# A change to a kernel

A Trainium2 kernel in Tile for eight cores. Each change is traced through the code before it is run; then its result is given, and at the end why.

## The reference

~~~python
import jax, jax.numpy as jnp
from jax import lax
import numpy as np
D_MODEL = 1024
BATCH = 1
SEQ = 512
DEPTH = 2
N_META = 16
EXPAND = 2
D_INNER = EXPAND * D_MODEL
N_A = DEPTH // 2
N_B = DEPTH - N_A
GLA_HEADS = 4
GLA_DK_TOTAL = D_INNER // 2
GLA_HEAD_K = GLA_DK_TOTAL // GLA_HEADS
GLA_HEAD_V = D_INNER // GLA_HEADS
GLA_GATE_RANK = 16
GLA_GATE_NORMALIZER = 16.0
GLA_CHUNK = 16
GLA_IN_COLS = 2 * GLA_DK_TOTAL + D_INNER + GLA_GATE_RANK + D_INNER
FOX_HEADS = 16
FOX_HEAD_DIM = D_INNER // FOX_HEADS
FOX_BLOCK = 128
FOX_IN_COLS = 2 * D_INNER
KV_COLS = 2 * D_INNER + FOX_HEADS
RMS_EPS = 1e-6
NEG_INF = -1e30
kernel_name = "gla_fox_yoco_meta_hybrid"
def rmsnorm(x, g):
    xf = x.astype(jnp.float32)
    y = xf * lax.rsqrt(jnp.mean(xf * xf, axis=-1, keepdims=True) + RMS_EPS)
    return (y * g.astype(jnp.float32)).astype(x.dtype)
def gla_chunked(q, k, v, log_a):
    B, L, H, dk = q.shape
    dv = v.shape[-1]
    n_chunks = L // GLA_CHUNK
    def to_chunks(t):
        return t.reshape(B, n_chunks, GLA_CHUNK, H, t.shape[-1]).transpose(1, 0, 3, 2, 4)
    qc, kc, vc, gc = to_chunks(q), to_chunks(k), to_chunks(v), to_chunks(log_a.astype(jnp.float32))
    causal = jnp.tril(jnp.ones((GLA_CHUNK, GLA_CHUNK), dtype=bool))
    def step(S, inp):
        qn, kn, vn, gn = inp
        b = jnp.cumsum(gn, axis=-2)
        b_last = b[..., -1:, :]
        q_dec = qn * jnp.exp(b)
        k_inv = kn * jnp.exp(-b)
        k_rem = kn * jnp.exp(b_last - b)
        attn = jnp.where(causal, jnp.einsum('bhik,bhjk->bhij', q_dec, k_inv), 0.0)
        o = jnp.einsum('bhij,bhjv->bhiv', attn, vn) + jnp.einsum('bhik,bhkv->bhiv', q_dec, S)
        S = jnp.exp(b_last[..., 0, :])[..., None] * S + jnp.einsum('bhjk,bhjv->bhkv', k_rem, vn)
        return S, o
    S0 = jnp.zeros((B, H, dk, dv), jnp.float32)
    _, o = lax.scan(step, S0, (qc, kc, vc, gc))
    return o.transpose(1, 0, 3, 2, 4).reshape(B, L, H, dv).astype(v.dtype)
def gla_layer(h, norm_g, w_in, w_gate_up, b_gate, head_norm_g, w_out):
    B, L, _ = h.shape
    proj = rmsnorm(h, norm_g) @ w_in
    o1 = GLA_DK_TOTAL
    o2 = 2 * GLA_DK_TOTAL
    o3 = o2 + D_INNER
    o4 = o3 + GLA_GATE_RANK
    q, k, v, g_low, r = jnp.split(proj, [o1, o2, o3, o4], axis=-1)
    log_a = jax.nn.log_sigmoid((g_low @ w_gate_up + b_gate).astype(jnp.float32)) / GLA_GATE_NORMALIZER
    q = q.reshape(B, L, GLA_HEADS, GLA_HEAD_K) * (GLA_HEAD_K ** -0.5)
    k = k.reshape(B, L, GLA_HEADS, GLA_HEAD_K)
    v = v.reshape(B, L, GLA_HEADS, GLA_HEAD_V)
    log_a = log_a.reshape(B, L, GLA_HEADS, GLA_HEAD_K)
    o = gla_chunked(q, k, v, log_a)
    o = rmsnorm(o, head_norm_g).reshape(B, L, D_INNER)
    return h + (o * jax.nn.silu(r)) @ w_out
def fox_shared_kv(h, kv_norm_g, w_kv, b_forget):
    B, L, _ = h.shape
    proj = rmsnorm(h, kv_norm_g) @ w_kv
    k, v, f_logit = jnp.split(proj, [D_INNER, 2 * D_INNER], axis=-1)
    k = k.reshape(B, L, FOX_HEADS, FOX_HEAD_DIM).transpose(0, 2, 1, 3)
    v = v.reshape(B, L, FOX_HEADS, FOX_HEAD_DIM).transpose(0, 2, 1, 3)
    log_f = jax.nn.log_sigmoid((f_logit + b_forget).astype(jnp.float32))
    cum = jnp.cumsum(log_f, axis=1).transpose(0, 2, 1)
    return k, v, cum
def fox_layer(h, norm_g, w_in, w_out, k, v, cum):
    B, L, _ = h.shape
    q, r = jnp.split(rmsnorm(h, norm_g) @ w_in, 2, axis=-1)
    q = q.reshape(B, L, FOX_HEADS, FOX_HEAD_DIM).transpose(0, 2, 1, 3) * (FOX_HEAD_DIM ** -0.5)
    bounds = [0, N_META] + list(range(N_META + FOX_BLOCK, L + 1, FOX_BLOCK))
    outs = []
    for start, end in zip(bounds[:-1], bounds[1:]):
        s = jnp.einsum('bhqd,bhkd->bhqk', q[:, :, start:end], k[:, :, :end]).astype(jnp.float32)
        s = s + cum[:, :, start:end, None] - cum[:, :, None, :end]
        causal = jnp.arange(start, end)[:, None] >= jnp.arange(end)[None, :]
        p = jax.nn.softmax(jnp.where(causal, s, NEG_INF), axis=-1)
        outs.append(jnp.einsum('bhqk,bhkd->bhqd', p.astype(v.dtype), v[:, :, :end]))
    o = jnp.concatenate(outs, axis=2).transpose(0, 2, 1, 3).reshape(B, L, D_INNER)
    return h + (o * jax.nn.silu(r)) @ w_out
def setup_float32(seed: int = 0) -> dict:
    key = jax.random.key(0)
    ks = jax.random.split(key, 16)
    f32 = jnp.float32
    nrm = lambda k, shape, scale: jax.random.normal(k, shape, f32) * scale
    return {
        "x": nrm(ks[0], (BATCH, SEQ, D_MODEL), 1.0),
        "meta_tokens": nrm(ks[1], (N_META, D_MODEL), 1.0),
        "norm_g": 1.0 + nrm(ks[2], (DEPTH, D_MODEL), 0.02),
        "gla_w_in": nrm(ks[3], (N_A, D_MODEL, GLA_IN_COLS), D_MODEL ** -0.5),
        "gla_w_gate_up": nrm(ks[4], (N_A, GLA_GATE_RANK, GLA_DK_TOTAL), GLA_GATE_RANK ** -0.5),
        "gla_b_gate": nrm(ks[5], (N_A, GLA_DK_TOTAL), 0.02),
        "gla_head_norm_g": 1.0 + nrm(ks[6], (N_A, GLA_HEAD_V), 0.02),
        "gla_w_out": nrm(ks[7], (N_A, D_INNER, D_MODEL), 0.5 * D_INNER ** -0.5),
        "kv_norm_g": 1.0 + nrm(ks[8], (D_MODEL,), 0.02),
        "fox_w_kv": nrm(ks[9], (D_MODEL, KV_COLS), D_MODEL ** -0.5),
        "fox_b_forget": nrm(ks[10], (FOX_HEADS,), 0.02),
        "fox_w_in": nrm(ks[11], (N_B, D_MODEL, FOX_IN_COLS), D_MODEL ** -0.5),
        "fox_w_out": nrm(ks[12], (N_B, D_INNER, D_MODEL), 0.5 * D_INNER ** -0.5),
        "final_norm_g": 1.0 + nrm(ks[13], (D_MODEL,), 0.02),
    }
def reference_float32(x, meta_tokens, norm_g, gla_w_in, gla_w_gate_up, gla_b_gate, gla_head_norm_g,
              gla_w_out, kv_norm_g, fox_w_kv, fox_b_forget, fox_w_in, fox_w_out, final_norm_g):
    B = x.shape[0]
    meta = jnp.broadcast_to(meta_tokens[None].astype(x.dtype), (B, N_META, D_MODEL))
    h = jnp.concatenate([meta, x], axis=1)
    k_sh = v_sh = cum_sh = None
    for layer in range(DEPTH):
        if layer < N_A:
            h = gla_layer(h, norm_g[layer], gla_w_in[layer], gla_w_gate_up[layer], gla_b_gate[layer],
                          gla_head_norm_g[layer], gla_w_out[layer])
        else:
            if layer == N_A:
                k_sh, v_sh, cum_sh = fox_shared_kv(h, kv_norm_g, fox_w_kv, fox_b_forget)
            j = layer - N_A
            h = fox_layer(h, norm_g[layer], fox_w_in[j], fox_w_out[j], k_sh, v_sh, cum_sh)
    h = rmsnorm(h, final_norm_g)
    return h[:, N_META:]
_drawn_inputs = setup_float32
def setup_float32(seed=0):
    import zlib
    import numpy as np
    out = dict(_drawn_inputs(seed))
    spreads = {}
    factors = {'norm_g': 4.274,
     'gla_b_gate': 8.0,
     'gla_head_norm_g': 8.0,
     'kv_norm_g': 8.0,
     'fox_b_forget': 8.0,
     'final_norm_g': 2.746}
    for name, (base, spread) in spreads.items():
        noise = np.random.default_rng([zlib.crc32(name.encode()), seed]).standard_normal(out[name].shape)
        drawn = base * np.exp(spread * noise) if base else spread * noise
        out[name] = __import__('jax').numpy.asarray(drawn.astype(out[name].dtype))
    for name, factor in factors.items():
        out[name] = (out[name] * factor).astype(out[name].dtype)
    return out
def setup_inputs():
    return {k: jnp.asarray(v).astype(jnp.bfloat16) for k, v in setup_float32(0).items()}
def reference(**inputs):
    out = reference_float32(**{k: v.astype(jnp.float32) for k, v in inputs.items()})
    return jax.tree.map(lambda v: v.astype(jnp.bfloat16), out)
~~~

## The kernel

This version passes the check below. Parts that the changes do not touch are left out, as marked.

~~~python
from contextlib import ExitStack
import numpy as np
import ml_dtypes
import concourse.bass as bass
import concourse.tile as tile
from concourse import mybir
ACT = mybir.ActivationFunctionType
ALU = mybir.AluOpType
BF = mybir.dt.bfloat16
F16 = mybir.dt.float16
F32 = mybir.dt.float32
U16 = mybir.dt.uint16
L = 528
HALF = 264
N = 88
M = 11
EPS = 1e-6
ALL8 = ("core_a", "core_b", "hbm")
HEAD4 = ("core_a", "core_b")
def input_shard_spec():
    return {
        "gla_w_gate_up": (None, None, HEAD4),
        "gla_b_gate": (None, HEAD4),
        "gla_w_out": (None, HEAD4, None),
        "fox_b_forget": (ALL8,),
        "fox_w_out": (None, ALL8, None),
    }
QI, QD, QL32, QL64 = 0, N, 2 * N, 2 * N + 32
KD, KL64, KL32 = 2 * N + 56, 3 * N + 56, 3 * N + 120
ETOT = 3 * N + 152
# ... lines 31 to 47 left out
def _pack(parts, dt):
    off, cols, o = {}, [], 0
    for k, v in parts.items():
        off[k] = (o, v.shape[1])
        o += v.shape[1]
        cols.append(v)
    return off, np.concatenate(cols, 1).astype(dt)
def _consts16():
    te, trem = _tables()
    a = np.arange(N)
    tri = (np.arange(128)[:, None] <= a[None, :]).astype(np.float64)
    return _pack({"te": te, "trem": trem, "id": np.eye(128), "tri": tri}, np.float16)
def _constsbf():
    neg = np.where(np.arange(N)[None, :] > np.arange(128)[:, None], 1e30, 0.0)
    return np.concatenate([np.eye(128), neg], 1).astype(ml_dtypes.bfloat16)
def _half_table():
    t = np.zeros((2, 128, N + 1))
    a = np.arange(N)
    t[1, a, a] = 1.0
    t[0, a[16:], a[16:]] = 1.0
    t[0, N + np.arange(16), np.arange(16)] = 1.0
    t[1, :, N] = 1.0
    return t.reshape(256, N + 1).astype(np.float16)
def _own_table():
    t = np.zeros((8, 128, 2 * M))
    m = np.arange(M)
    for c in range(8):
        t[c, c * M + m, m] = 1.0
        t[c, N + m, M + m] = 1.0
    return t.reshape(1024, 2 * M).astype(ml_dtypes.bfloat16)
def _sel_table():
    t = np.zeros((128, 2 * N))
    p = np.arange(N)
    t[8 + p % 8, p] = 1.0
    t[p[:, None], N + p[None, :]] = p[:, None] // 8 == p[None, :] // 8
    return t.astype(ml_dtypes.bfloat16)
class Plan:
    HOP = 0.17
    def __init__(self, arrivals, resources, fill):
        self.fill = fill
        self.window = 0.25
        self.lean = {"ACT": 0.0, "DVE": 0.0, "POOL": 0.0}
        self.free = {}
        self.time = dict(arrivals)
        self.res = {k: [0.0] * n for k, n in resources.items()}
        self.chains = []
    def add(self, gen, prio, after=0.0):
        self.chains.append([list(prio), gen, after, None, next(gen), (after, None)])
    def start(self, chain):
        engs, durs, deps, acq, rel, sig = chain[4]
        low = 0.0
        base, on = chain[5] if "^" in deps else chain[2:4]
        for d in deps:
            if d == "^":
                continue
            if d.lstrip("?") not in self.time:
                return None
            if d[0] == "?":
                continue
            low = max(low, self.time[d] + self.HOP)
        need = {}
        for a in acq:
            need[a] = need.get(a, 0) + 1
        for a, n in need.items():
            if len(self.res[a]) < n:
                return None
            low = max(low, sorted(self.res[a])[n - 1] + self.HOP)
        best = None
        for eng, dur in zip(engs, durs):
            t = base + (self.HOP if on not in (None, eng) else 0.03 if eng == "PE" else 0.12)
            t = max(t, self.free.get(eng, 0.0), low)
            cost = t + dur + (self.lean[eng] if len(engs) > 1 else 0.0)
            if best is None or cost < best[0]:
                best = (cost, t, eng, dur)
        return best[1:]
    def run(self):
        while self.chains:
            cand = [(self.start(c), i) for i, c in enumerate(self.chains)]
            cand = [(x, i) for x, i in cand if x is not None]
            assert cand, [c[4] for c in self.chains]
            first = min(x[0] for x, i in cand)
            (t, eng, dur), i = min(((x, i) for x, i in cand if x[0] <= first + self.window),
                                   key=lambda x: (self.chains[x[1]][0][0], x[0][0]))
            c = self.chains[i]
            engs, durs, deps, acq, rel, sig = c[4]
            if eng == "PE":
                self.fill(t - self.free.get(eng, 0.0))
            end = t + dur
            self.free[eng] = end
            for a in acq:
                self.res[a].sort()
                self.res[a].pop(0)
            for a in rel:
                a, _, lag = a.partition("@")
                self.res[a].append(end + float(lag or 0))
            for a in sig:
                a, _, lag = a.partition("@")
                self.time[a] = end + float(lag or 0)
            if "^" not in deps:
                c[5] = (c[2], c[3])
            if "^" not in deps or end >= c[2]:
                c[2], c[3] = end, eng
            if len(c[0]) > 1:
                c[0].pop(0)
            try:
                c[4] = c[1].send(eng)
            except StopIteration:
                self.chains.pop(i)
def step(eng, dur, deps="", acq="", rel="", sig=""):
    durs = dur if isinstance(dur, tuple) else (dur,)
    return eng.split("/"), durs, deps.split(), acq.split(), rel.split(), sig.split()
ORDER = []
AFTER = []
SLACK = (0.25, 0.0)
def pe(cols):
    return cols / 1950.0
def kernel(tc, ins, outs):
    nc = tc.nc
    out = outs[0]
    V, S, T, G = nc.vector, nc.scalar, nc.tensor, nc.gpsimd
# ... lines 168 to 174 left out
    with ExitStack() as ctx:
        P = ctx.enter_context(tc.sbuf_pool(name="persist", bufs=1))
        W = ctx.enter_context(tc.sbuf_pool(name="work", bufs=2))
        PS = ctx.enter_context(tc.psum_pool(name="ps", bufs=1))
        def bank(shape, dt=F32):
            return PS.tile(shape, dt, tag="mm", name="mm", bufs=7)
# ... lines 181 to 184 left out
        def q_sync(dst, src):
            nc.sync.dma_start(out=dst, in_=src)
        def wload(dst, src):
            nc.sync.dma_start(out=dst, in_=src.rearrange("(k p) c -> p k c", p=128))
        xt = [P.tile([N + 16, 1024], BF, name="x0"), P.tile([N, 1024], BF, name="x1"), P.tile([N, 1024], BF, name="x2")]
# ... lines 190 to 193 left out
        wk = P.tile([128, 8, 256], BF, name="wk", tag="wk")
        wq = P.tile([128, 8, 256], BF, name="wq", tag="wq")
        wv = P.tile([128, 8, 512], BF, name="wv", tag="wv")
        wr = P.tile([128, 8, 512], BF, name="wr", tag="wr")
        wg = P.tile([128, 8, 16], BF, name="wg")
        rows1 = P.tile([16, 128], BF, name="rows1")
        rows = P.tile([20, 128], BF, name="rows")
        kbf = P.tile([128, 128 + N], BF, name="kbf")
        hsel = P.tile([128, N + 1], F16, name="hsel")
        k16 = P.tile([128, c16.shape[1]], F16, name="k16")
        wup = P.tile([17, 256], BF, name="wup")
        S.dma_start(out=rows1[:], in_=ins["norm_g"][:, :].flatten().rearrange("(k p) -> k p", p=128))
        S.dma_start(out=wup[0:16, :], in_=ins["gla_w_gate_up"][0, :, :])
        S.dma_start(out=wg[:], in_=gw[0, :, 4096:4112].rearrange("(k p) c -> p k c", p=128))
        G.dma_start(out=kbf[:], in_=dbf[:, :])
        G.dma_start(out=wup[16:17, :], in_=ins["gla_b_gate"][:, :])
        q_sync(hsel[:], dhalf[bass.ds(half * 128, 128), :])
        q_sync(xt[1][:], xin[0, bass.ds(half * 264 + 72, N), :])
        wload(wk[:], gw[0, :, bass.ds(head * 256 + 1024, 256)])
        q_sync(xt[2][:], xin[0, bass.ds(half * 264 + 160, N), :])
        wload(wv[:, :, 0:256], gw[0, :, bass.ds(head * 512 + 2048, 256)])
        q_sync(k16[:], d16[:, :])
        wload(wv[:, :, 256:512], gw[0, :, bass.ds(head * 512 + 2304, 256)])
        G.dma_start(out=rows[0:8, :], in_=ins["kv_norm_g"][:].rearrange("(k p) -> k p", p=128))
        G.dma_start(out=rows[8:16, :], in_=ins["final_norm_g"][:].rearrange("(k p) -> k p", p=128))
        G.dma_start(out=rows[16:20, :], in_=ins["gla_head_norm_g"][:, :].flatten().rearrange("(k p) -> k p", p=128))
        wload(wq[:], gw[0, :, bass.ds(head * 256, 256)])
        wload(wr[:, 0:4], gw[0, 0:512, bass.ds(head * 512 + 4112, 512)])
        wload(wr[:, 4:8], gw[0, 512:1024, bass.ds(head * 512 + 4112, 512)])
        voff = cid * 256
        kvw, fw = ins["fox_w_kv"], ins["fox_w_in"]
        w2 = dict((nm, P.tile([128, 8, 256], BF, name="w2" + nm)) for nm in "kq")
        wload(w2["k"][:], kvw[:, bass.ds(voff, 256)])
        wload(w2["q"][:], fw[0, :, bass.ds(voff, 256)])
        w2["v"] = P.tile([128, 8, 258], BF, name="w2v")
        bf_row = P.tile([1, 2], BF, name="bf_row")
        q_sync(bf_row[:], ins["fox_b_forget"][:].rearrange("(o c) -> o c", o=1))
        wo1 = P.tile([128, 4, 1024], BF, name="wo1")
        nc.sync.dma_start(out=wo1[:], in_=ins["gla_w_out"][0, :, :].rearrange("(k p) c -> p k c", p=128))
        wload(w2["v"][:, :, 0:256], kvw[:, bass.ds(voff + 2048, 256)])
        with nc.allow_non_contiguous_dma(reason="two forget columns"):
            wload(w2["v"][:, :, 256:258], kvw[:, bass.ds(cid * 2 + 4096, 2)])
        xo = []
        osel = P.tile([128, 2 * M], BF, name="osel")
        ksel = P.tile([N, 2 * N], BF, name="ksel")
        wo2 = []
        def late_loads():
            yield step("SP", 2.4, "rs21", sig="xo@2.0 ksel@2.2")
            for j in range(2):
                xo.append(P.tile([N + M, 1024], BF, name="xo%d" % j, tag="xo%d" % j))
            xo.append(P.tile([N + M, 1024], BF, name="xo2"))
# ... lines 245 to 253 left out
            w = w2["r"] = P.tile([128, 8, 256], BF, name="w2r")
            wload(w[:], fw[0, :, bass.ds(voff + 2048, 256)])
            yield step("SP", 1.6, "rb00 rb01 rb10 rb11 rb20 rb21", sig="wo2@2.0")
            w = P.tile([128, 2, 1024], BF, name="wo2", tag="wo2")
            wo2.append(w)
            nc.sync.dma_start(out=w[:], in_=ins["fox_w_out"][0, :, :].rearrange("(k p) c -> p k c", p=128))
        def c16v(name, n=None, m=None):
            o, w = o16[name]
            return k16[0:(n or 128), o:o + (m or w)]
        id16 = c16v("id")
        idb = kbf[:, 0:128]
        negm = kbf[:, 128:128 + N]
        ones_bf = P.tile([128, 128], BF, name="ones_bf")
        V.memset(ones_bf[:], 1.0)
        warm = P.tile([128, 256], BF, name="warm")
        V.memset(warm[:], 1.0)
        ones_row = P.tile([1, 128], BF, name="ones_row")
        V.memset(ones_row[:], 1.0)
        epsc = P.tile([128, 1], F32, name="epsc")
        V.memset(epsc[:], EPS)
        epsy = P.tile([128, 1], F32, name="epsy")
        V.memset(epsy[:], EPS / 4096.0)
        wps = PS.tile([128, 512], F32, name="wps")
        def fill(gap):
            cols = int((gap - 0.1) * 1500)
            while cols >= 128:
                c = min(cols, 256)
                T.matmul(wps[:, 0:c], ones_bf[:], warm[:, 0:c], start=True, stop=True)
                cols -= c
        fill(1.3)
        gains = P.tile([128, 36], F32, name="gains")
# ... lines 285 to 287 left out
        ghead = P.tile([128, 4], F32, name="ghead")
        sflag = P.tile([128, 1], F32, name="sflag")
        V.tensor_copy(sflag[:], hsel[:, N:N + 1])
        ktl = []
        gtl = []
        for b in range(3):
            t = P.tile([128, 2, 5, N], BF, name="ktd%d" % b)
            G.memset(t[:], 0.0)
            ktl.append(t)
            t = P.tile([128, N], F16, name="gtx%d" % b)
            V.memset(t[:], 1.0)
            gtl.append(t)
        KT = P.tile([128, 2, L], F16, name="KT")
        QT = P.tile([128, 2, L], F16, name="QT")
        SR = P.tile([128, 2, L], F16, name="SR")
        xv = P.tile([128, 5, 8, N], F16, name="xv", tag="wv")
        XV = [xv[:, t] for t in range(5)] + [P.tile([128, 8, N], F16, name="xv5", tag="xw0")[:]]
        V2 = [P.tile([N, 256], F16, name="V2_%d" % t) for t in range(6)]
        FL = [P.tile([N, 2, 2], F16, name="FL%d" % t) for t in range(6)]
        CB = P.tile([128, 2, L], F32, name="CB", tag="wq")
        h1 = [P.tile([128, 2 * M, 8], F16, name="h1_%d" % j) for j in range(3)]
        rs1 = [P.tile([128, 8, 64], F16, name="rs1_%d" % i) for i in range(2)]
        rs2 = [P.tile([128, 8, 64], F16, name="rs2_%d" % i) for i in range(2)]
        ra = [P.tile([128, 8, 8 * M], F16, name="ra%d" % j) for j in range(3)]
        rb = [P.tile([128, 2, 8, 8, M], F16, name="rb%d" % j) for j in range(3)]
        rc = [P.tile([128, 8, 8 * M], F16, name="rc%d" % t) for t in range(6)]
        rd = [P.tile([N, 8, 128], BF, name="rd%d" % t) for t in range(6)]
        shared = [t[:] for t in rs1 + rs2 + ra + rb + rc + rd]
        cc = ctx.enter_context(
            tc.collective(replica_groups=[list(range(8))], shared_outs=shared, sems=25))
        def send(dst, src, sem, **kw):
            n = cc.remote_dma_broadcast_einops(dst, src, remote_sem=cc.sems[sem], **kw)
            cc.wait_inc(cc.sems[sem], n, acquire=[dst])
        def evac(eng, dst, src, scale=None):
            if eng == "ACT":
                if scale is None:
                    S.copy(dst, src)
                else:
                    S.activation(dst, src, ACT.Copy, scale=scale)
            elif scale is None:
                V.tensor_copy(dst, src)
            else:
                V.tensor_scalar_mul(dst, src, scale)
        def on(e):
            return G if e == "POOL" else V
        def rstd_from(dst, src, n, inv, eps=None):
            S.activation(dst, src, ACT.Ln, bias=epsc[0:n, :] if eps is None else eps, scale=inv)
            S.activation(dst, dst, ACT.Exp, bias=0.0, scale=-0.5)
        def silu(dst, rp, shape, width, sig, gain=None):
            yield step("DVE", 0.07 + width * 1.04e-3, acq="sil", rel="ps")
            rcl = W.tile([128] + shape, F16, name="sil_r")
# ... lines 339 to 341 left out
            e = W.tile([128] + shape, F32, name="sil_e")
# ... lines 343 to 346 left out
            sg = W.tile([128] + shape, F16, name="sil_s")
# ... lines 348 to 356 left out
        B = [dict() for _ in range(3)]
        def more_gains():
            yield step("PE", 0.12, "rows", acq="ps")
            gps2 = bank([128, 20], BF)
            T.transpose(gps2[:], rows[:], idb[0:20, 0:20])
            yield step("DVE", 0.18, rel="ps", sig="gains")
            V.tensor_copy(gains[:, 16:36], gps2[:])
            V.tensor_scalar_mul(ghead[:], gains[:, 32:36], 1.0 / 64.0)
        bfb = P.tile([N, 2], F32, name="bfb")
        def bias():
            yield step("PE", 0.1, "bfr", acq="ps")
            bp = bank([N, 2])
            T.matmul(bp[:], ones_row[:, 0:N], bf_row[:], start=True, stop=True)
            yield step("DVE", 0.07, rel="ps", sig="bfb")
            V.tensor_copy(bfb[:], bp[:])
        pick = [("hsel", hsel[0:N + 16, 0:N]), ("kbf", idb[0:N, 0:N])]
        def prep0(b):
# ... lines 374 to 382 left out
            xw = d["xw"] = P.tile([128, 8, N], F16, name="xw%d" % b, tag="xw%d" % b)
# ... lines 384 to 391 left out
        def norm0(b):
            d = B[b]
            n = N if b else N + 16
            junk = W.tile([n, 1024], BF, name="junk", tag="z")
            rs = P.tile([n, 1], F32, name="xrs%d" % b)
            rq = P.tile([n, 1], F32, name="xrq%d" % b)
# ... lines 398 to 405 left out
            dg = P.tile([n, N], F16, name="dg%d" % b)
# ... lines 407 to 411 left out
            rn = d["rn"] = P.tile([128, N], F16, name="rn%d" % b)
            evac(e, rn[:], bp[:])
            e = yield step("DVE/POOL", (0.46, 1.5), "xw%d" % b, sig="xn%d" % b)
            d["xn"] = P.tile([128, 8, N], F16, name="xn%d" % b)
            on(e).tensor_mul(d["xn"][:], d["xw"][:], rn[:].unsqueeze(1).broadcast_to([128, 8, N]))
        def prep(b):
            d = B[b]
            rows_n = N
            junk = W.tile([N + 16, 1024], BF, name="junk", tag="z")
            rs = P.tile([N, 1], F32, name="xrs%d" % b)
            rq = P.tile([N, 1], F32, name="xrq%d" % b)
# ... lines 423 to 430 left out
            dg = P.tile([N, N], F16, name="dg%d" % b)
            V.tensor_scalar_mul(dg[:], idb[0:N, 0:N], rs[:])
            xn = P.tile([128, 8, N], F16, name="xn%d" % b)
# ... lines 434 to 445 left out
        def gate(b):
# ... lines 447 to 463 left out
            ab = P.tile([N, 256], F32, name="ab%d" % b)
# ... lines 465 to 470 left out
            la = P.tile([N, 256], F16, name="la%d" % b)
            V.scalar_tensor_tensor(la[:], lg[:], 0.0, ab[:], op0=ALU.min, op1=ALU.subtract)
            d["la"] = la
        def kk(b):
# ... lines 475 to 482 left out
            ks = P.tile([128, 2, N], F16, name="ks%d" % b)
# ... lines 484 to 488 left out
        def vv(b):
# ... lines 490 to 498 left out
            vt = W.tile([128, 4, N], F16, name="vt", tag="u")
# ... lines 500 to 505 left out
            vs = P.tile([N, 512], F16, name="vs%d" % b)
            evac(e, vs[:], vq[:])
            d["vs"] = vs
        def rem(b):
# ... lines 510 to 522 left out
            ers = W.tile([N, 256], F32, name="ers")
            S.activation(ers[:], er[:], ACT.Exp)
            yield step("DVE", 0.34, rel="ps ers", sig="kr%d" % b)
            kr = P.tile([N, 256], F16, name="kr%d" % b)
# ... lines 527 to 529 left out
            dec = P.tile([128, 2], F32, name="dec%d" % b)
            S.activation(dec[:], dps[:], ACT.Exp)
            d["dec"] = dec
        def state(b):
# ... lines 534 to 540 left out
            st = P.tile([128, 2, 512], F16, name="st%d" % b)
# ... lines 542 to 550 left out
        def handoff(i):
            yield step("POOL", 0.1, "st2%d" % i, sig="rs1%d@0.85" % i)
            send(rs1[i][:], B[2]["st"][:, i, :].rearrange("p (r f) -> p r f", f=64), i, rearrange="R p S f -> S p R f")
            s2 = P.tile([128, 1024], F16, name="s2_%d" % i, tag="xo%d" % i)[:, 0:512].rearrange("p (h s f) -> p h s f", h=4, s=2)
            ev = rs1[i][:].rearrange("p (h s) f -> p h s f", s=2)[:, :, 0, :]
            for s in range(2):
                e = yield step("ACT/DVE", (0.32, 0.14), "rs1%d" % i + " ^" * s)
                evac(e, s2[:, :, s, :], ev)
            yield step("POOL", 0.1, sig="rs2%d@0.85" % i)
            send(rs2[i][:], s2.rearrange("p h s f -> p (h s) f"), 20 + i, rearrange="R p S f -> S p R f")
        def carry(b):
            yield step("DVE", 0.13, "dec%d" % (b - 1) + (" sc1" if b == 2 else ""), sig="sc%d" % b)
            sc = P.tile([128, 2], F32, name="sc%d" % b)
            if b == 1:
                V.tensor_scalar_mul(sc[:], B[0]["dec"][:], sflag[:])
            else:
                V.tensor_mul(sc[:], B[1]["sc"][:], B[1]["dec"][:])
            B[b]["sc"] = sc
        def qq(b):
            d = B[b]
            yield step("PE", pe(16 * N), "xn%d wq" % b, acq="ps")
            qp = bank([128, 2, N])
            for c in range(2):
                for k in range(8):
                    T.matmul(qp[:, c, :], wq[:, k, c * 128:(c + 1) * 128], d["xn"][:, k, :], start=k == 0, stop=k == 7)
            e = yield step("ACT/DVE", (0.2, 0.25), rel="ps", sig="q%d" % b)
            q = P.tile([128, 2, N], F16, name="qs%d" % b)
            evac(e, q[:], qp[:])
            d["q"] = q
        def ee(b):
            d = B[b]
            yield step("PE", pe(2 * ETOT), "la%d k16" % b, acq="ps ps")
            es = P.tile([128, 2, ETOT], F32, name="es%d" % b)
# ... lines 584 to 593 left out
        def lv(b):
            d = B[b]
            e = yield step("DVE/POOL", (0.6, 1.15), "q%d es%d ks%d" % (b, b, b), sig="lv%d" % b)
            q, ks, es, kt, E = d["q"], d["ks"], d["es"], ktl[b], on(e)
            d["ql32"] = P.tile([128, 2, 32], BF, name="ql32_%d" % b)
            d["ql64"] = P.tile([128, 2, 24], BF, name="ql64_%d" % b)
            E.tensor_mul(d["ql64"][:], q[:, :, 64:N], es[:, :, QL64:QL64 + 24])
            E.tensor_mul(d["ql32"][:], q[:, :, 32:64], es[:, :, QL32:QL32 + 32])
            E.tensor_mul(kt[:, :, 3, 0:64], ks[:, :, 0:64], es[:, :, KL64:KL64 + 64])
            E.tensor_mul(kt[:, :, 4, 0:32], ks[:, :, 0:32], es[:, :, KL32:KL32 + 32])
        def qix(b):
            d = B[b]
            e = yield step("DVE/POOL", (0.26, 0.45), "q%d es%d" % (b, b), sig="qi%d" % b)
            qi = P.tile([128, 2, N], F16, name="qi%d" % b)
            qx = P.tile([128, 2, N], F16, name="qx%d" % b)
            d["qi"], d["qx"] = qi, qx
            on(e).tensor_mul(qi[:], d["q"][:], d["es"][:, :, QI:QI + N])
            e = yield step("DVE/POOL", (0.26, 0.45), "sc%d" % b if b else "", sig="qx%d" % b)
            sc = d["sc"][:].unsqueeze(2).broadcast_to([128, 2, N]) if b else sflag[:].unsqueeze(1).broadcast_to([128, 2, N])
            on(e).tensor_mul(qx[:], qi[:], sc)
        def aa(b):
# ... lines 615 to 618 left out
            qd = P.tile([128, 2, N], BF, name="qd%d" % b)
# ... lines 620 to 625 left out
            for s, (a, z) in enumerate(ends):
# ... lines 627 to 632 left out
                for lt, rt in terms:
                    for i in range(2):
                        cnt += 1
                        T.matmul(ap[:, a:z], lt[:, i, :], rt[:, i, :], start=cnt == 1, stop=cnt == 2 * len(terms))
            yield step("DVE", 0.16, rel="ps", sig="at%d" % b)
            at = P.tile([N, N], F16, name="at%d" % b)
            V.tensor_mul(at[:], ap[:], c16v("tri", N))
            d["at"] = at
        def rr(b):
            d = B[b]
            yield step("PE", pe(16 * N), "xn%d wr0 wr1 ?gains" % b, acq="ps")
            rp = bank([128, 4, N])
            for c in range(4):
                if c == 2:
                    yield step("PE", pe(16 * N))
                for k in range(8):
                    T.matmul(rp[:, c, :], wr[:, k, c * 128:(c + 1) * 128], d["xn"][:, k, :], start=k == 0, stop=k == 7)
            sr = P.tile([128, 4, N], F16, name="sr%d" % b)
            d["sr"] = sr
            yield from silu(sr[:], rp[:], [4, N], 4 * N, "sr%d" % b, ghead[:].unsqueeze(2).broadcast_to([128, 4, N]))
        def orms(b):
            d = B[b]
            yield step("ACT", 0.36, "u%d" % b, rel="ps", sig="sq%d" % b)
            sq = W.tile([128, 4, N], BF, name="sq")
# ... lines 657 to 662 left out
            rs = d["rs"] = P.tile([128, N], F32, name="ors%d" % b)
# ... lines 664 to 666 left out
        def oy(b):
# ... lines 668 to 680 left out
            u = W.tile([128, 4, N], F16, name="u", tag="u")
            V.tensor_mul(u[:], op[:], d["sr"][:])
            yield step("PE", pe(16 * N), "wo1", acq="ps ya")
            ys = []
            def ymm(hf):
                y = bank([128, 4, N])
                for k in range(4):
                    for c in range(4):
                        kc = (hf * 4 + k) * 128
                        T.matmul(y[:, k, :], wo1[:, c, kc:kc + 128], u[:, c, :], start=c == 0, stop=c == 3)
                ys.append(y)
            ymm(0)
            yield step("PE", pe(16 * N), acq="ps")
            ymm(1)
            ya = W.tile([128, N, 8], F16, name="ya", tag="ya", bufs=3)
# ... lines 696 to 700 left out
        def tok_major(y):
            return y[:].rearrange("p k n -> p n k")
        XR = {}
        XB = []
        def resid(j):
            yield step("PE", 0.2, "xo", acq="ps")
            xp = bank([128, 2 * M, 8])
            for k in range(8):
                T.matmul(xp[:, :, k], xo[j][:, k * 128:(k + 1) * 128], osel[0:N + M, :], start=True, stop=True)
            e = yield step("ACT/DVE", (0.2, 0.25), rel="ps", sig="xr%d" % j)
            XR[j] = P.tile([128, 2 * M, 8], BF, name="xr%d" % j)
            evac(e, XR[j][:], xp[:])
        def rms_steps(h, m, out):
            yield step("ACT", 0.2, rel="")
            sq = W.tile([128, 2 * M, 8], BF, name="hsq", bufs=4)
            S.activation(sq[:, 0:m, :], h, ACT.Square)
            yield step("PE", 0.2, acq="ps")
            sp = bank([128, m])
            for k in range(8):
                T.matmul(sp[:], ones_bf[:], sq[:, 0:m, k], start=k == 0, stop=k == 7)
            yield step("ACT", 0.42, rel="ps")
            rstd_from(out, sp[:], 128, 1.0 / 1024.0)
        def owner1(j):
# ... lines 724 to 730 left out
            r = P.tile([128, m], F32, name="hr%d" % j)
            yield from rms_steps(hp[:], m, r[:])
            yield step("DVE", 0.25)
            if not XB:
                XB.append(P.tile([128, 2048], F16, name="xb", tag="wo2"))
# ... lines 736 to 745 left out
        def fold(nm, g0):
            c = 258 if nm == "v" else 256
            for k in range(8):
                yield step("POOL", 0.57, "gains w2" + nm, sig="f" + nm if k == 7 else "")
                w = w2[nm]
                t = w2s[nm] = w[:].bitcast(F16)
                G.tensor_mul(t[:, k, :], w[:, k, :], gains[:, g0 + k:g0 + k + 1].broadcast_to([128, c]))
        def both(t, j):
            return t.rearrange("p c (h n) -> p c h n", h=2)[:, :, :, j * N:(j + 1) * N]
# ... lines 755 to 771 left out
        def relay(t):
            e = yield step("DVE/POOL", (0.25, 0.9), "rb%d%d" % (t % 3, t // 3), sig="xv%d" % t)
            on(e).tensor_copy(XV[t].rearrange("p k (r t) -> p k r t", t=M), rb[t % 3][:, t // 3].rearrange("p r k t -> p k r t"))
        def vproj(t):
# ... lines 776 to 781 left out
            f = P.tile([N, 2], F32, name="f%d" % t)
            ab = P.tile([N, 2], F32, name="fa%d" % t)
# ... lines 784 to 796 left out
        def vevac(t):
            e = yield step("ACT/DVE", (0.28, 0.34), "vp%d f%d" % (t, t), rel="ps", sig="V%d" % t)
            evac(e, V2[t][:], VP[t][:, 0:256])
        VP = {}
# ... lines 801 to 815 left out
                    V.tensor_scalar_add(CB[:, h, t0:mk], cp[:, h, :], CB[:, h, t0 - 1:t0])
        PP = {}
        SM, DN, PT = {}, {}, {}
        U2W = 12 * N
        WR = P.tile([128, U2W + 4 * 6 * N], F16, name="wr2", tag="wr")
        U = {}
        def scores(t, h):
# ... lines 823 to 825 left out
            need = " ".join("K%d" % j for j in range(min(t, 2) + 1)) + " Q%d" % (t % 3)
            yield step("PE", pe(mk + N), need + " ?CB%d" % t, acq=" ".join(["ps"] * len(segs)) + " p")
            sps = []
            for a, e in segs:
# ... lines 830 to 834 left out
                sps.append(sp)
            yield step("DVE", 0.08 + 0.19 * (len(segs) - 1) + mk * 1.04e-3, "CB%d" % t, acq="z", rel=" ".join(["ps"] * len(segs)))
            z = W.tile([N, L], F32, name="z", tag="z")
            mx = W.tile([N, 2], F32, name="mx", bufs=4)
            last = len(segs) - 1
            for i, (a, e) in enumerate(segs):
                V.tensor_tensor_reduce(out=z[:, a:e], in0=sps[i][:], in1=CB[0:N, h, a:e], op0=ALU.add, op1=ALU.min, scale=1.0,
                                       scalar=mx[:, 0:1] if i else 3e38, accum_out=mx[:, i:i + 1])
            yield step("ACT", 0.3 + mk * 0.83e-3, rel="z", sig="e%d%d" % (t, h))
            p = W.tile([N, L], F16, name="p", bufs=4)
            if t not in SM:
                SM[t] = W.tile([N, 2], F32, name="sm")
            S.activation(p[:, 0:mk], z[:, 0:mk], ACT.Exp, bias=mx[:, last:last + 1], scale=-1.0, accum_out=SM[t][:, h:h + 1])
            PP[t, h] = p
        def norm(t):
            yield step("DVE", 0.07, "e%d0 e%d1" % (t, t))
            V.reciprocal(SM[t][:], SM[t][:])
            e = yield step("DVE/POOL", (0.26, 0.45), sig="n%d" % t)
            DN[t] = W.tile([N, 2, N], F16, name="dn")
            on(e).tensor_mul(DN[t][:], id16[0:N, 0:N].unsqueeze(1).broadcast_to([N, 2, N]), SM[t][:].unsqueeze(2).broadcast_to([N, 2, N]))
        def tr(t, h):
            mk = t * N + N
            nb = 1 + (t == 5)
            yield step("PE", pe(mk), "n%d" % t, acq="ps pts" + " ps" * (nb - 1), rel="p@0.2")
            p, dn = PP[t, h], DN[t]
            pts = PT[t, h] = WR[:, U2W + len(PT) % 4 * 6 * N:][0:N, 0:6 * N].rearrange("p (j n) -> p j n", n=N)
            groups = [list(range(t + 1))] if nb == 1 else [[0, 1, 2], [3, 4, 5]]
            pt = []
            for js in groups:
                b = bank([N, len(js), N])
                pt.append(b)
                for i, j in enumerate(js):
                    T.matmul(b[:, i, :], p[:, j * N:(j + 1) * N], dn[:, h, :], start=True, stop=True)
            for js, b in zip(groups, pt):
                n = len(js) * N
                e = yield step("ACT/DVE", (0.06 + n * 0.83e-3, 0.07 + n * 1.04e-3), "^" if js[0] else "", rel="ps", sig="pt%d%d" % (t, h) if js[-1] == t else "")
                evac(e, pts[:, js[0]:js[-1] + 1, :], b[:])
        def pv(t):
            t0 = t * N
            mk = t0 + N
            yield step("PE", pe(2 * mk), "pt%d0 pt%d1 " % (t, t) + " ".join("V%d" % i for i in range(t + 1)) + " ?SR%d" % (t % 3), acq="ps", rel="pts pts")
            op = bank([128, 2, N])
            for h in range(2):
                for j in range(t + 1):
                    T.matmul(op[:, h, :], V2[j][:, h * 128:(h + 1) * 128], PT[t, h][:, j, :], start=j == 0, stop=j == t)
            yield step("DVE", 0.26, "SR%d" % (t % 3), rel="ps", sig="uu%d" % t)
            U[t] = WR[:, t * 2 * N:(t + 1) * 2 * N].rearrange("p (h n) -> p h n", h=2)
            V.tensor_mul(U[t], op[:], SR[:, :, t0:mk])
        def y2(t):
            yield step("PE", pe(8 * N), "uu%d wo2" % t, acq="ps ya")
            yb = W.tile([128, N, 8], F16, name="yb", tag="ya", bufs=3)
# ... lines 886 to 901 left out
        GT, SUM = [], []
        def tail_consts():
            yield step("PE", 0.07, "ksel rows", acq="ps")
            g = bank([N, 128])
            T.matmul(g[:], ksel[0:20, 0:N], rows[:], start=True, stop=True)
            e = yield step("ACT/DVE", (0.17, 0.2), rel="ps")
            GT.append(P.tile([N, 128], F32, name="gt"))
            evac(e, GT[0][:], g[:])
            e = yield step("DVE/POOL", (0.15, 0.3), sig="gT")
            SUM.append(P.tile([N, N], F32, name="sum"))
            on(e).tensor_copy(SUM[0][:], ksel[0:N, N:2 * N])
        def owner2(t):
# ... lines 914 to 918 left out
                T.matmul(hp[:], rc[t][:, i, :], id16, start=False, stop=i == 7)
            yield step("ACT", 0.26)
            sq = W.tile([N, 128], BF, name="sq2")
            ss = W.tile([N, 1], F32, name="ss2", bufs=3)
            S.activation(sq[:], hp[:], ACT.Square, scale=1.0 / 32.0, accum_out=ss[:])
            yield step("PE", 0.08, "gT", acq="ps")
            sp = bank([N, 1])
            T.matmul(sp[:], SUM[0][:], ss[:], start=True, stop=True)
            yield step("ACT", 0.4, rel="ps")
            r = W.tile([N, 1], F32, name="r2", bufs=3)
            rstd_from(r[:], sp[:], N, 1.0)
            yield step("DVE", 0.27, rel="ps")
            xf = P.tile([N, 128], BF, name="xf%d" % t)
# ... lines 932 to 935 left out
        def final(t):
            yield step("SP", 1.0, "rd%d" % t)
            if t == 0:
                nc.sync.dma_start(out=out[0, 6:72, :].flatten().rearrange("(r q d) -> q r d", r=6, d=128), in_=rd[0][:, 2:8, :])
                nc.sync.dma_start(out=out[0, 0:6, :].flatten().rearrange("(q d) -> q d", d=128), in_=rd[0][40:N, 1, :])
            else:
                nc.sync.dma_start(out=out[0, t * N - 16:t * N + N - 16, :].flatten().rearrange("(r q d) -> q r d", r=8, d=128), in_=rd[t][:])
        plan = Plan(
            dict(x0=3.75, kbf=3.9, hsel=4.3, wg=4.2, x1=5.15, x2=7.65, wk=7.1, wup=7.1, wv0=9.25, k16=9.8, wv1=11.4, rows=5.5,
                 wq=13.0, wr0=14.6, wr1=16.2, w2k=17.75, w2q=19.35, bfr=19.6, wo1=22.75, w2v=24.7),
            dict(ps=7, ers=2, sil=2, ya=3, z=2, p=4, pts=4),
            fill)
        chains = []
# ... lines 949 to 971 left out
        for i, c in enumerate(chains):
            plan.add(c, ORDER[i] if ORDER else [i], AFTER[i] if AFTER else 0.0)
        plan.window, plan.lean["ACT"] = SLACK
        plan.free["PE"] = 3.5
        with tc.manual_schedule():
            plan.run()
        print("PLAN", {k: round(v, 1) for k, v in plan.time.items()})
~~~

## The check

Each version is built for the chip and then run in the instruction-level simulator with its race detector on. The run must end, and the outputs must be finite and agree with the reference within bounds. A version can fail by a data race, a semaphore race, a deadlock, NaN or inf, wrong values, a read of memory that it has not written, or a refusal by the build. The simulator fills memory that was never written with NaN and refuses most reads of bytes that still belong to an earlier tile. Tile gives a tile its slot at its first write; tiles of one tag take their slots in the order in which the code first writes them, while other ready work may be reordered; a deadlock over slots is found when the kernel is built.

## Change 1, to the kernel above

~~~diff
--- before.py
+++ after.py
@@ -156,9 +156,170 @@
 def step(eng, dur, deps="", acq="", rel="", sig=""):
     durs = dur if isinstance(dur, tuple) else (dur,)
     return eng.split("/"), durs, deps.split(), acq.split(), rel.split(), sig.split()
-ORDER = []
-AFTER = []
-SLACK = (0.25, 0.0)
+ORDER = [
+    [164.5, -13.79, -271.37],
+    [573.3, 285.66, 365.84, 461.68, 565.24, 648.35, 863.86],
+    [-390.47, -347.44, -266.25, -277.35, -440.84, -592.85, -923.93],
+    [-75.24, -586.38],
+    [394.49, -168.3, -109.3, -156.83, -193.16],
+    [112.37, 122.97, -84.1, 128.92],
+    [532.7, 531.0, 1021.74],
+    [561.51, 395.76, -381.81],
+    [134.73, -70.86, -169.04, -222.23, -427.05, -338.68, -476.68],
+    [173.65, -196.55, -360.22, -177.07, -153.75, -569.49, -688.49],
+    [-1287.37, -1326.86],
+    [-40.84, 53.74, 399.15, 243.17, 710.31],
+    [-473.63, -229.94, -527.95, -578.21],
+    [333.02, 332.7, 815.3],
+    [-439.25, -319.61, -490.44, -504.42, -382.08, -64.35, -95.3],
+    [-519.32, -471.23, -772.51, -670.31, -653.5, -970.14, -938.34],
+    [-294.92, -186.22],
+    [237.57, 543.31, 674.76, 463.29, 639.93],
+    [854.54, 202.23, 357.37, 726.75],
+    [-115.77, -58.4, -121.67],
+    [195.37, 301.49, -383.62, -20.05],
+    [537.3, 30.9, -250.34, -80.36],
+    [-367.92, -807.78],
+    [1220.28],
+    [123.71],
+    [48.28, -121.25, -192.61, 166.17, 494.51, 221.22, 502.51],
+    [-182.85, -28.46, -13.32, 448.41],
+    [220.39, 232.57],
+    [268.94, 35.37, 240.07, 232.06, 350.84, 134.02, 470.36, 367.16],
+    [-185.92, -896.58],
+    [85.46, 522.46, 398.39],
+    [-696.37],
+    [-160.73, -156.4, -145.19],
+    [423.65, 40.73],
+    [-604.88, -692.43, -951.75, -976.61, -874.55, -993.03, -865.28, -804.52],
+    [-781.44, -539.38, -761.71, -713.52, -303.58, -507.95, -251.59],
+    [-32.67, -55.55, 284.5, -355.81],
+    [663.49, 534.35],
+    [391.09, 181.23, 50.15, 159.01, 366.28, 220.79, 213.31, 157.92],
+    [326.8, 801.45],
+    [388.79, 785.74, 744.43],
+    [-1201.08],
+    [-329.25, 5.07, -85.11],
+    [728.36, 1183.18],
+    [336.92, 243.48, 401.62, 689.97, 364.35, 370.04, 301.56, 411.56],
+    [558.59, 438.66, 434.31, 495.21, 791.26, 808.21, 439.9],
+    [219.66, 250.54, 319.88, 573.38],
+    [696.86, 333.79],
+    [850.22, 927.68, 925.74, 943.89, 696.08, 760.7, 764.26, 663.89],
+    [1201.39, 374.29],
+    [-205.8, -75.64, 399.85],
+    [772.24],
+    [620.85, 525.07, 351.38],
+    [583.7, 681.76],
+    [709.19, 618.21, 652.06, 617.81, 625.15, 702.52, 758.23, 660.93],
+    [-70.83, -246.22, 124.28],
+    [97.93, 164.5],
+    [261.57, 234.04, 575.66, 289.48, 154.44, 174.98, 418.91, 317.85],
+    [539.59, 335.36, 76.67, 408.08, 540.64, 482.19, 248.99, 322.44],
+    [618.19, 449.7, 409.35, 476.57, 292.41, 569.71, 762.02, 778.8],
+    [124.27, 243.88, 388.97, 340.45, 345.08, 667.82, 661.89, 461.54],
+    [-39.7, -441.18, -275.47],
+    [-159.51, 10.2, -335.28],
+    [92.11, -554.63, -27.59],
+    [-213.57],
+    [-581.91, -803.64, -746.69, -759.2, -993.32, -824.88, -827.66, -565.71],
+    [-184.94],
+    [-188.47, -333.35],
+    [-37.88, -288.52, -264.58],
+    [167.16, 52.3, -235.37],
+    [37.32, -107.73, 221.59],
+    [190.29, 195.13, -252.39],
+    [-45.77],
+    [1035.08, 772.86, 959.96, 1137.67, 992.95, 732.38, 916.73, 527.76],
+    [358.99],
+    [309.54, -667.54],
+    [80.17, 83.82, 243.93],
+    [-306.71, 48.21, 370.67],
+    [-558.14, -585.51, -481.27, -365.2, -614.24, -400.59, -589.36],
+    [144.85, 60.81],
+    [-12.71, -90.58],
+    [466.91, -69.61],
+    [-374.47, -1217.74],
+    [-752.11, -496.01, -522.05, -1055.47, -904.6, -1299.66],
+    [791.84, 1194.43, 885.59],
+    [-608.36, -728.1, -1066.97],
+    [1211.01],
+    [118.58, 79.98, 138.15, 252.54, -219.45, -43.29, -260.12, -360.06],
+    [-58.99],
+    [-156.66, 55.44],
+    [-434.68, -697.02, -538.6],
+    [-155.81, -25.58, 86.52],
+    [356.0, 451.84, 699.26, 456.32, 93.03, 157.96, 343.41],
+    [242.78, -4.46],
+    [-209.1, -249.48],
+    [44.05, 422.9],
+    [-479.79, -369.07],
+    [-180.01, 270.02, 362.19, 203.15, 148.01, 96.07],
+    [-246.47, -261.99, -398.75, -399.29, -321.61, -253.84, -624.95],
+    [628.93],
+    [318.37],
+    [18.87, 46.23, 272.57, 282.53, 487.61, 638.27, 566.91, 384.98],
+    [1084.71],
+    [120.06, -155.69],
+    [462.68, 356.82, 834.0],
+    [-127.28, -8.02, -425.73],
+    [36.07, 53.85, 122.74, 346.95, 553.22, 211.89, 436.91],
+    [206.0, 315.56],
+    [1007.67, 772.36],
+    [398.41, 42.62],
+    [481.19, 1411.19],
+    [-207.67, 88.33, 274.28, 435.42, 91.68, 191.61],
+    [19.28, -38.19, -176.18, 91.15, 332.58, 390.29, 42.63],
+    [-490.15],
+    [214.13],
+    [297.83, 12.48, 261.38, -298.32, -44.84, -97.61, -348.79, -536.9],
+    [81.27],
+    [100.5, 415.84],
+    [-216.02, -379.11, -500.2],
+    [-260.03, 206.38, 329.19],
+    [-938.07, -411.48],
+    [63.31, 864.07],
+    [-76.9, -776.63],
+    [65.45, 61.81],
+    [145.9, 183.97, 140.32, -46.44, 2.68, -114.14],
+    [46.85, -301.98, 3.66, -268.62, -393.81, -682.75, -684.23],
+    [170.9],
+    [-496.21],
+    [99.87, -144.21, -240.04, -163.07, -176.4, -173.94, 10.73, -256.05],
+    [939.69],
+    [-250.36, -686.33],
+    [423.28, 46.48, 146.88],
+    [271.76, 115.69, 413.35],
+    [-275.63, -248.97],
+    [104.37, 525.91],
+    [95.9, -30.29],
+    [505.4, -654.24],
+    [-1051.58, -1136.7, -1267.09, -1301.4, -1457.53, -1271.92],
+    [565.18, 776.15, 480.83, 679.15, 500.34, 632.32, 1068.17],
+    [314.77],
+    [40.52, 49.21],
+    [-10.35, 219.76, -11.77],
+    [-198.92, -277.28, -565.85],
+    [-334.98, 486.61],
+    [-290.37, -217.71, -369.18, -396.09, -189.86, -295.63],
+    [530.14, 410.31, 377.63, 401.49, 275.02, 61.07, 369.79],
+    [306.97],
+    [-322.41, -64.95, -46.97, 10.99, -123.25, -192.8, -224.91],
+    [26.06],
+]
+AFTER = [
+    0.00, 0.00, 0.00, 8.41, 0.00, 14.19, 19.84, 0.00, 0.00, 0.00, 0.00, 8.49, 0.00, 0.00, 11.34,
+    0.00, 0.00, 15.98, 0.00, 0.00, 0.00, 0.00, 0.00, 0.00, 0.00, 0.00, 0.00, 31.95, 0.00, 0.00,
+    13.48, 0.00, 0.00, 0.00, 21.53, 28.20, 30.86, 0.00, 0.00, 16.94, 0.00, 17.85, 24.36, 0.00,
+    23.12, 0.00, 0.00, 37.96, 0.00, 24.31, 26.39, 0.00, 0.00, 0.00, 22.54, 0.00, 38.84, 0.00, 0.00,
+    0.00, 47.22, 0.00, 0.00, 42.95, 0.00, 44.84, 46.06, 0.00, 52.86, 51.12, 0.00, 59.66, 0.00, 0.00,
+    0.00, 0.00, 0.00, 0.00, 58.05, 0.00, 0.00, 0.00, 0.00, 0.00, 0.00, 43.82, 48.06, 0.00, 0.00,
+    51.21, 0.00, 52.43, 0.00, 0.00, 0.00, 0.00, 0.00, 0.00, 0.00, 73.59, 47.43, 50.31, 0.00, 0.00,
+    58.19, 56.00, 0.00, 0.00, 0.00, 0.00, 0.00, 0.00, 0.00, 0.00, 55.32, 0.00, 60.36, 0.00, 0.00,
+    0.00, 0.00, 0.00, 0.00, 0.00, 61.27, 0.00, 71.91, 0.00, 0.00, 0.00, 0.00, 0.00, 0.00, 0.00,
+    67.88, 0.00, 69.95, 0.00, 0.00, 76.23, 0.00, 70.17, 0.00, 0.00, 0.00, 0.00, 0.00, 0.00, 0.00,
+]
+SLACK = (0.02, -0.1)
 def pe(cols):
     return cols / 1950.0
 def kernel(tc, ins, outs):
@@ -816,6 +977,7 @@
                     V.tensor_scalar_add(CB[:, h, t0:mk], cp[:, h, :], CB[:, h, t0 - 1:t0])
         PP = {}
         SM, DN, PT = {}, {}, {}
+        FREE, SLOT = list(range(4)), {}
         U2W = 12 * N
         WR = P.tile([128, U2W + 4 * 6 * N], F16, name="wr2", tag="wr")
         U = {}
@@ -843,21 +1005,22 @@
             yield step("ACT", 0.3 + mk * 0.83e-3, rel="z", sig="e%d%d" % (t, h))
             p = W.tile([N, L], F16, name="p", bufs=4)
             if t not in SM:
-                SM[t] = W.tile([N, 2], F32, name="sm")
+                SM[t] = W.tile([N, 2], F32, name="sm", bufs=6)
             S.activation(p[:, 0:mk], z[:, 0:mk], ACT.Exp, bias=mx[:, last:last + 1], scale=-1.0, accum_out=SM[t][:, h:h + 1])
             PP[t, h] = p
         def norm(t):
             yield step("DVE", 0.07, "e%d0 e%d1" % (t, t))
             V.reciprocal(SM[t][:], SM[t][:])
             e = yield step("DVE/POOL", (0.26, 0.45), sig="n%d" % t)
-            DN[t] = W.tile([N, 2, N], F16, name="dn")
+            DN[t] = W.tile([N, 2, N], F16, name="dn", bufs=6)
             on(e).tensor_mul(DN[t][:], id16[0:N, 0:N].unsqueeze(1).broadcast_to([N, 2, N]), SM[t][:].unsqueeze(2).broadcast_to([N, 2, N]))
         def tr(t, h):
             mk = t * N + N
             nb = 1 + (t == 5)
             yield step("PE", pe(mk), "n%d" % t, acq="ps pts" + " ps" * (nb - 1), rel="p@0.2")
             p, dn = PP[t, h], DN[t]
-            pts = PT[t, h] = WR[:, U2W + len(PT) % 4 * 6 * N:][0:N, 0:6 * N].rearrange("p (j n) -> p j n", n=N)
+            slot = SLOT[t, h] = FREE.pop(0)
+            pts = PT[t, h] = WR[:, U2W + slot * 6 * N:][0:N, 0:6 * N].rearrange("p (j n) -> p j n", n=N)
             groups = [list(range(t + 1))] if nb == 1 else [[0, 1, 2], [3, 4, 5]]
             pt = []
             for js in groups:
@@ -874,6 +1037,7 @@
             mk = t0 + N
             yield step("PE", pe(2 * mk), "pt%d0 pt%d1 " % (t, t) + " ".join("V%d" % i for i in range(t + 1)) + " ?SR%d" % (t % 3), acq="ps", rel="pts pts")
             op = bank([128, 2, N])
+            FREE.extend([SLOT[t, 0], SLOT[t, 1]])
             for h in range(2):
                 for j in range(t + 1):
                     T.matmul(op[:, h, :], V2[j][:, h * 128:(h + 1) * 128], PT[t, h][:, j, :], start=j == 0, stop=j == t)
@@ -919,13 +1083,13 @@
                 T.matmul(hp[:], rc[t][:, i, :], id16, start=False, stop=i == 7)
             yield step("ACT", 0.26)
             sq = W.tile([N, 128], BF, name="sq2")
-            ss = W.tile([N, 1], F32, name="ss2", bufs=3)
+            ss = W.tile([N, 1], F32, name="ss2", bufs=6)
             S.activation(sq[:], hp[:], ACT.Square, scale=1.0 / 32.0, accum_out=ss[:])
             yield step("PE", 0.08, "gT", acq="ps")
             sp = bank([N, 1])
             T.matmul(sp[:], SUM[0][:], ss[:], start=True, stop=True)
             yield step("ACT", 0.4, rel="ps")
-            r = W.tile([N, 1], F32, name="r2", bufs=3)
+            r = W.tile([N, 1], F32, name="r2", bufs=6)
             rstd_from(r[:], sp[:], N, 1.0)
             yield step("DVE", 0.27, rel="ps")
             xf = P.tile([N, 128], BF, name="xf%d" % t)
@@ -941,8 +1105,8 @@
             else:
                 nc.sync.dma_start(out=out[0, t * N - 16:t * N + N - 16, :].flatten().rearrange("(r q d) -> q r d", r=8, d=128), in_=rd[t][:])
         plan = Plan(
-            dict(x0=3.75, kbf=3.9, hsel=4.3, wg=4.2, x1=5.15, x2=7.65, wk=7.1, wup=7.1, wv0=9.25, k16=9.8, wv1=11.4, rows=5.5,
-                 wq=13.0, wr0=14.6, wr1=16.2, w2k=17.75, w2q=19.35, bfr=19.6, wo1=22.75, w2v=24.7),
+            dict(x0=4.2, kbf=3.9, hsel=4.35, wg=4.15, x1=5.15, x2=7.45, wk=6.9, wup=5.2, wv0=9.0, k16=9.6, wv1=11.2, rows=6.9,
+                 wq=12.8, wr0=14.4, wr1=16.0, w2k=17.6, w2q=19.2, bfr=19.4, wo1=22.5, w2v=24.5),
             dict(ps=7, ers=2, sil=2, ya=3, z=2, p=4, pts=4),
             fill)
         chains = []
@@ -975,4 +1139,3 @@
         plan.free["PE"] = 3.5
         with tc.manual_schedule():
             plan.run()
-        print("PLAN", {k: round(v, 1) for k, v in plan.time.items()})
~~~

### Trace

1. Hunks in order.
   - Hunk 1 fills `ORDER` and `AFTER` and sets `SLACK = (0.02, -0.1)`. It touches no buffer, only the order in which `Plan.run` resumes the chains.
   - Hunk 2 adds `FREE, SLOT = list(range(4)), {}`.
   - Hunk 3 gives tags `sm` and `dn` six buffers (two before), and takes the `pts` offset in `WR` from `FREE.pop(0)` in place of `len(PT) % 4`.
   - Hunk 4 returns two slots to `FREE` in `pv`.
   - Hunk 5 gives `ss2` and `r2` six buffers (three before).
   - Hunk 6 changes estimated arrival times.
   - Hunk 7 drops a print.

2. Are the tables long enough for `ORDER[i]` and `AFTER[i]`? The header `-156,9 +156,170` means 164 added lines against 3 removed with 6 of context. `AFTER` takes 12 lines with its brackets and `SLACK` one, leaving 151, so `ORDER` has 149 entries. The `AFTER` rows hold 15 numbers except the third (13.48, three zeros, 21.53, 28.20, 30.86, two zeros, 16.94, 0, 17.85, 24.36, 0), which holds 14: 9 × 15 + 14 = 149. The two tables agree. The code that fills `chains` is left out, so the count of chains itself stays unseen.

3. Can a priority list run out inside a chain? `if len(c[0]) > 1: c[0].pop(0)` keeps the last number, so a list shorter than the chain cannot raise. `add` copies with `list(prio)`. Nothing is indexed past its end.

4. Can the new order let a reader be emitted before its writer? `start` returns `None` while `d.lstrip("?") not in self.time`, and `sig` names enter `self.time` only when their step is taken. Priority chooses among startable steps only. One wrinkle: `sig` is recorded before `c[1].send(eng)` emits the code, but the send follows in the same loop trip, with no other chain between. For step-generated signals, a consumer is therefore emitted after its producer. `AFTER` only raises `c[2]`, a start-time base; it removes no dependency.

5. Are changed arrivals dangerous, for example `wup=5.2` against 7.1? They are keys in `self.time` from the start, before and after. The loads are emitted above the plan, so the consumer instruction still follows the DMA in program order and its wait is generated from tile accesses. The numbers move order, not waits. No name in the dict was added or lost: x0, kbf, hsel, wg, x1, x2, wk, wup, wv0, k16, wv1, rows, wq, wr0, wr1, w2k, w2q, bfr, wo1, w2v on both sides.

6. The `pts` slots. Can `FREE.pop(0)` meet an empty list? The plan holds `pts=4`. `tr` lists `acq="ps pts"`, popped in `run` just before its generator is resumed, where `FREE.pop(0)` executes. `pv` lists `rel="pts pts"`, appended just before the generator runs `bank(...)` and `FREE.extend(...)`. In run order the two counts move in the same trip. First trip: resource 4, `FREE` = [0,1,2,3]; a `tr` takes 0, resource 3, list [1,2,3]. After four `tr` steps both are empty and a fifth `tr` gets `None` from `len(self.res[a]) < n`. After a `pv` both hold 2. The last `tr`, the twelfth, needs at least eight slots returned, four `pv`. The counts never disagree.

7. Does a reused slot overwrite probabilities still being read? `FREE.extend` stands before the `pv` matmuls in text, but those matmuls follow in the same generator resumption, before any later `tr` can pop. The later `evac(e, pts[:, js[0]:js[-1] + 1, :], b[:])` is thus emitted after the reads of `PT[t, h]`, on another engine, and the write-after-read wait comes from the access to the shared tile `WR`. `PT[t, h]` keeps its view, so `pv` reads the slot its own `tr` wrote. Closed by the single resumption.

8. Bounds of the view. Slot 3 starts at 12·88 + 3·528 = 2640; with `0:6 * N` it ends at 3168, and `WR` has 1056 + 4·528 = 3168 columns. `U[5]` ends at 6·176 = 1056, where slot 0 begins. Tag `wr` is sized by the 8192-byte weight against 6336 bytes here. For t = 5 both groups write columns 0..5, matching `pv`'s j range; for t = 0 only column 0 is written and read.

9. Six `sm` buffers: could a seventh tile appear? `if t not in SM` makes one per t, t = 0..5, so each has its own slot and no first write waits for a release, whichever head runs first. `norm` waits for both `e%d0 e%d1`, hence both accumulator columns are written before `reciprocal`. `DN` is likewise once per t. `ss` and `r` are once per `owner2(t)`, six in all. These four tags no longer depend on order. Growth is four `dn` of 352 bytes plus small tiles, about 1.4 KiB of data plus any padding; the total is not formed here.

10. Tags still short of their users. `p` has 4 buffers, acquired in `scores`' PE step and released in `tr`; at most four live in emission order. `z` has 2, acquired and released likewise; `mx` has 4, with one pending tile for each of at most two live `z`. `ya` has 3 under resource 3. Banks: 7 with resource 7, and `tr(5,h)` acquires two and releases two.

11. Could four `p` tiles be taken by four different t with one head each, leaving `norm` unable to run? The resource count permits that; `run` would then stop on `assert cand`. It depends on the numbers of the 149 lists, whose chain assignment is in left-out lines. Nothing printed drives it: `scores` of one t share the same readiness signals for both heads.

12. Tags without a counter include `u` (2 buffers, `vt` three times and `u` three times) and `sq` in `orms`. A third write emitted before the PE reads of both earlier tiles would hold DVE or ACT on later PE work, and a loop would follow only if PE earlier needed that engine's later work. With `plan.window` at 0.02 the run is close to earliest-start, but steps queued behind one busy PE have equal starts, so priority does decide there. `u` is read in `oy`'s immediately next two PE steps. A pile-up of three is not shown by any printed line, nor excluded by one.

13. Tags shared across phases include `WR` on `wr`, `xv` on `wv`, `CB` on `wq`, `xo0` on `s2_0`. Late first writes are safe when the old readers are emitted earlier. `K0` comes through the broadcast of `oy(0)`; `rr(2)` needs `wr1` at 16.0, far ahead of attention. `late_loads` waits on `rs21` only, so `handoff(0)` must have written `s2_0` first; the two handoffs have parallel steps, gated by `st20` and `st21`, whose emission in `state` is left out. A reversal is not shown.

14. PSUM neighbours: each accumulating loop in `rr`, `qq`, `tr` and `pv` sits between yields, or in its own bank. The Trainium skill's PSUM page says a `start` clears the whole bank's bits over the written quadrants; `rr` yields between c = 1 and 2, with completed groups, and `rp` owns its bank, so another chain's `start` goes elsewhere.

15. Weighing. No certain fault was found. The residual risk is a slot deadlock from the reordered uncounted tags (step 12) or the aliases (step 13), then the plan's assertion. The riskiest new access is the reused `pts` write, closed by `FREE.extend([SLOT[t, 0], SLOT[t, 1]])` standing in the same resumption as both the `pts` release and the reading matmuls. The forecast is a pass.

Verdict before the run: it passes the check (chance of passing: 77 in 100).

### Result

The version passed the check.

## Why change 1 passed

A near version gave wrong values:

~~~text
AssertionError: relative error 1.922434e-01 > 2e-2
assert 0.19224343221494425 < 0.02
~~~

From that version to this one:

~~~diff
--- before.py
+++ after.py
@@ -978,4 +978,5 @@
         PP = {}
         SM, DN, PT = {}, {}, {}
+        FREE, SLOT = list(range(4)), {}
         U2W = 12 * N
         WR = P.tile([128, U2W + 4 * 6 * N], F16, name="wr2", tag="wr")
@@ -1019,5 +1020,6 @@
             yield step("PE", pe(mk), "n%d" % t, acq="ps pts" + " ps" * (nb - 1), rel="p@0.2")
             p, dn = PP[t, h], DN[t]
-            pts = PT[t, h] = WR[:, U2W + len(PT) % 4 * 6 * N:][0:N, 0:6 * N].rearrange("p (j n) -> p j n", n=N)
+            slot = SLOT[t, h] = FREE.pop(0)
+            pts = PT[t, h] = WR[:, U2W + slot * 6 * N:][0:N, 0:6 * N].rearrange("p (j n) -> p j n", n=N)
             groups = [list(range(t + 1))] if nb == 1 else [[0, 1, 2], [3, 4, 5]]
             pt = []
@@ -1036,4 +1038,5 @@
             yield step("PE", pe(2 * mk), "pt%d0 pt%d1 " % (t, t) + " ".join("V%d" % i for i in range(t + 1)) + " ?SR%d" % (t % 3), acq="ps", rel="pts pts")
             op = bank([128, 2, N])
+            FREE.extend([SLOT[t, 0], SLOT[t, 1]])
             for h in range(2):
                 for j in range(t + 1):
~~~

The easiest place to break was slot reuse in `WR`. `acq="ps pts"` only counts free slots. In the near version `len(PT) % 4` chose which one, by the order of `tr` steps. That is right only if the slot it names has already come back.

The new `ORDER` can break this. If `tr` runs (1,0), (0,0), (0,1), (1,1), they take slots 0, 1, 2, 3. `pv(0)` frees 1 and 2, so the count admits a fifth `tr`; `len(PT)` is 4, giving slot 0, which `pv(1)` has not read. If that `tr`'s `evac` is emitted before those matmuls, it is ordered and they read another block's weights: finite, no race. This fits `relative error 1.922434e-01 > 2e-2`. The order actually met is not printed, so this interleaving is one example only; that some slot was rewritten too early follows from the two versions differing in nothing but the slot choice.

Now `FREE.pop(0)` takes a slot not yet used, or one that `FREE.extend([SLOT[t, 0], SLOT[t, 1]])` returned. The extend and the matmuls of `pv` share one resumption, so any later `tr` writes after them in program order, and Tile adds the wait. The deciding rule comes from the code: a count of free slots does not name one. The kernel before the change kept `len(PT) % 4`; with `ORDER = []` its chain-order priorities likely kept returns in turn.

On a chip. No chip run of this version is shown, and a pass in the simulator leaves that open.

The trace in hindsight. Steps 6 and 7 decided it: `FREE` moves with the `pts` count, and "Closed by the single resumption" holds for the matmuls of `pv`. They did not say that the replaced rotation fails under the new `ORDER`, though that was the danger removed.

Step 1 is false in "only the order": the second number of `SLACK` sets `plan.lean["ACT"]`, which enters the cost in `start`, so a step marked `ACT/DVE` can also move to the other engine. Step 10 is loose in "likewise": `scores` acquires `z` in its DVE step and releases it in its ACT step, not in `tr`. Step 13's "`late_loads` waits on `rs21` only" holds for the first step, after which the `xo` tiles are made, but not for the whole generator: the `wo2` step waits for six signals, `rb00` to `rb21`.

Steps 2, 11, 12 and 13 rested partly on left-out lines (`chains`, `state`); step 13's source of `K0` was a guess. The pass settles that no index ran past the 149 entries, that no `assert cand` fired, and that neither the uncounted `u` and `sq` nor the shared tags deadlocked.

To carry over. When a kernel's issue order is retuned, check every hand-made slot rotation guarded only by a count: the slot taken must be one whose reader has already been emitted, even if slots return out of turn.
